# A change to a kernel

A Trainium2 kernel in raw Bass. Each change is traced through the code before it is run; then its result is given, and at the end why.

## The inputs

From the reference program:

~~~python
D_MODEL = 1024
BATCH = 1
SEQ = 256
DEPTH = 2
CTX_LEN = 256
GRID_W = 64
N_MIXERS = 2
N_HEADS = 16
N_KV_HEADS = 4
HEAD_DIM = D_MODEL // N_HEADS
KV_GROUP = N_HEADS // N_KV_HEADS
ROPE_PAIRS_PER_AXIS = HEAD_DIM // 4
ROPE_THETA = 10000.0
Q_BLOCK = 128
CONV_WIDTH = 31
CONV_PAD = CONV_WIDTH // 2
D_FF = (((8 * D_MODEL + 2) // 3 + 255) // 256) * 256
N_CONV_LAYERS = (DEPTH + N_MIXERS - 1) // N_MIXERS
N_ATTN_LAYERS = DEPTH // N_MIXERS
N_MOD = 6
EPS = 1e-6
HEAD_DIM_2 = 64
ROPE_DIMS = HEAD_DIM_2 // 4
ROPE_THETA_2 = 500000.0
CONV_W = 3
CONV_WIDTH_2 = 512
DIFF_HEADS = 4
DIFF_V_DIM = 2 * HEAD_DIM_2
NSA_HEADS = 8
NSA_GROUPS = 2
NSA_HPG = NSA_HEADS // NSA_GROUPS
CMP_BLOCK = 32
CMP_STRIDE = 16
SEL_BLOCK = 64
SEL_TOPK = 16
N_LOCAL_SEL = 2
WINDOW = 512
PHI_HIDDEN = 128
BRANCH_WIDTH = 512
N_BRANCHES = 3
D_FF_2 = 2816
ALPHA = (2 * DEPTH) ** 0.25
BETA = (8 * DEPTH) ** -0.25
LN_EPS = 1e-5
NEG = -1e30
BIG = 1e30
D_IN = sum(COL_SIZES)
def setup_inputs(seed=0):
    out = dict(first_inputs(seed))
    for name, value in second_inputs(seed + 1).items():
        if name != "x":
            out[name + "_2"] = value
    return out
def setup_inputs(seed=0):
    import zlib
    import numpy as np
    out = dict(_drawn_inputs(seed))
    spreads = {}
    factors = {'conv_b_pw1': 8.0,
     'conv_b_dw': 7.356,
     'conv_ln_b': 8.0,
     'conv_b_pw2': 6.771,
     'attn_q_g': 8.0,
     'attn_k_g': 8.0,
     'diff_subln_2': 8.0,
     'nsa_cmp_pos_2': 7.119,
     'ffn_conv_b_2': 6.073}
    for name, (base, spread) in spreads.items():
        noise = np.random.default_rng([zlib.crc32(name.encode()), seed]).standard_normal(out[name].shape)
        drawn = base * np.exp(spread * noise) if base else spread * noise
        out[name] = __import__('jax').numpy.asarray(drawn.astype(out[name].dtype))
    for name, factor in factors.items():
        out[name] = (out[name] * factor).astype(out[name].dtype)
    return out
~~~

## The kernel

This version passes the check below. Parts that the changes do not touch are left out, as marked.

~~~python
import numpy as np
from contextlib import ExitStack
import concourse.bass as bass
from concourse import mybir
F32 = mybir.dt.float32
F32R = mybir.dt.float32r
ACT = mybir.ActivationFunctionType
ALU = mybir.AluOpType
AX = mybir.AxisListType.X
D = 1024
T = 256
FT = 22
PIECE = 1024
NRAW = 7
NPIECE = 5
NTMP = 11
AHEAD = NPIECE - 1
# ... lines 18 to 22 left out
CONVW = 31
# ... lines 24 to 26 left out
CHUNKS = [(i, min(CHUNK, CONVW - i)) for i in range(0, CONVW, CHUNK)]
# ... lines 28 to 40 stand in the diff
def stream_blocks():
    b = []
    def group(tiles, k0=0, kt=8):
        for k in range(k0, k0 + kt):
# ... lines 45 to 58 stand in the diff
            run([(name, (l,), c0 + j * 128) for j in range(j0, j0 + n) for name, c0 in up], FIRST, then=() if j0 else then)
# ... lines 60 to 78 stand in the diff
        z(*[o + 128 * m for m in range(4) for o in (2048, 1536)], first=FIRST)
# ... lines 80 to 97 left out
    out, at = [], 0
# ... lines 99 to 105 left out
def vec_plan():
    off, at = {}, 0
    for name, n in (("c", 8), ("c_ctx", 8), ("b_mod", 96), ("norm_g", 64), ("conv_b_pw1", 16), ("conv_w_dw", 248),
# ... lines 109 to 111 left out
                    ("ffn_conv_w_2", 264), ("ffn_conv_b_2", 88), ("nsa_phi_w2_2", 512)):
# ... lines 113 to 119 stand in the diff
def const_plan():
    off, at = {}, 0
# ... lines 122 to 131 left out
    def sig(self, name, *points):
        if name not in self.sems:
            self.sems[name] = self.make(name)
        self.value[name] = self.value.get(name, 0) + 1
        for p in points:
            assert not self.final or self.point[p] == (name, self.value[name]), p
            assert self.final or p not in self.point, p
            self.point[p] = (name, self.value[name])
        return self.sems[name]
    def on(self, *point):
        if not self.final:
            return None, 0
        name, v = self.point[point]
        return self.sems[name], v
# ... lines 146 to 150 left out
    def wait_ge(self, s, v):
        if s is not None and v > self.got.get(id(s), 0):
            self.e.wait_ge(s, v)
            self.got[id(s)] = v
# ... lines 155 to 162 left out
        self.ev, self.bufs, self.turn, self.held, self.until, self.before = ev, {}, {}, {}, {}, {}
    def place(self, stage, name, kind, ids, aps):
        self.bufs[stage, name] = (kind, ids, aps)
        self.turn[stage, name] = 0
# ... lines 167 to 181 left out
    def at(self, key):
        if key not in self.until:
            return next(iter(self.until.values()))[1]
        return self.until[key][1]
def build(nc, wstream, vecs_d, const_d, xin, out):
# ... lines 187 to 193 left out
    stretch_end = {}
    for s, p in enumerate(split_of):
        stretch_end[s] = max(n for n in range(s, min(s + 40, len(split_of)))
                             if not any(q in israw for q in range(p, split_of[n])))
    blocks = [(at // PIECE, at % PIECE, blk[6], at % PIECE + blk[6] == PIECE, blk[0]) for at, blk in plan]
    ctx = ExitStack()
    with ctx:
        def sb(name, shape, dt=F32):
            return ctx.enter_context(nc.sbuf_tensor(name, shape, dt))
        raw = sb("raw", [128, NRAW, PIECE])
# ... lines 204 to 209 left out
        VEC = sb("VEC", [128, nvec])
        CON = sb("CON", [128, ncon])
# ... lines 212 to 218 stand in the diff
            held = [nc.sbuf_tensor(name, shape, dt) for name, shape, dt in specs]
# ... lines 220 to 231 left out
        banks = [ctx.enter_context(nc.psum_tensor(f"pb{i}", [128, 512], F32)) for i in range(8)]
        ev = Events(lambda name: ctx.enter_context(nc.semaphore(name)))
        sig, on, now = ev.sig, ev.on, ev.now
        s_raw = [ctx.enter_context(nc.semaphore(f"raw_landed{i}")) for i in range(NRAW)]
        s_vec, s_con, s_rest, s_x, s_out = (ctx.enter_context(nc.semaphore(n)) for n in (
            "vec_landed", "con_landed", "rest_landed", "x_landed", "out_landed"))
        vec_in, con_in, rest_in, x_in = (s_vec, 16), (s_con, 16), (s_rest, 32), (s_x, 32)
# ... lines 239 to 245 stand in the diff
        slots.place(0, "small", "small", range(8), [SM[:, 16 + 12 * i:28 + 12 * i] for i in range(8)])
        slots.place(-2, "pm", "bank", range(0, 5), [b[:, :] for b in banks[0:5]])
# ... lines 248 to 253 left out
        slots.place(0, "dg", "dg", range(3), [DG[:, i, :, :, :] for i in range(3)])
        slots.place(0, "rt", "rt", range(2), [rtb[:, i, :] for i in range(2)])
# ... lines 256 to 265 stand in the diff
            scratch(11 + 10 * l, fa=[7, 8], cp=[9], cr=[10])
# ... lines 267 to 271 left out
        def con(name, a=0, b=None, p0=0, p1=128):
            n = dict(CONSTS)[name]
            return CON[p0:p1, coff[name] + a:coff[name] + (n if b is None else b)]
        def vec(name, i=0, n=1):
            return VEC[:, voff[name] + i:voff[name] + i + n]
# ... lines 277 to 280 left out
        def H2(k):
            return Hh[:, k * 512:(k + 1) * 512], Hl[:, k * 512:(k + 1) * 512]
# ... lines 283 to 303 left out
        cmp_v = [MOD[0:15].rearrange("p a b c -> p (a b c)")[:, 0:128],
# ... lines 305 to 311 stand in the diff
            if ahead == AHEAD:
                return min(s + ahead, stretch_end[s])
            return min(s + ahead, len(split_of) - 1)
        def on_pool(s):
            tag = turn_tag.get(s, "")
# ... lines 317 to 349 left out
        def tensor(e):
# ... lines 351 to 361 left out
            def bank(ring, key, *until):
                for u in slots.take(part[0], ring, key, *until):
                    w.wait_ge(*u)
                return slots.at(key)
            def lin(keys, kt, src, n, xon, until=None):
                got = [bank("pm", ("lin",) + key, *(until(key) if until else [("ev",) + key])) for key in keys]
                for k in range(kt):
                    for ti, key in enumerate(keys):
                        p, o, last = block("w")
                        hi, lo = (x[:, turn_of[p] % NPIECE, o:o + 128] for x in (whi, wlo))
                        turn_tag.setdefault(turn_of[p], key[0])
                        for key_ in keys:
                            tile_turn[key_] = turn_of[p]
                        xh, xl = src(k)
                        dst = got[ti][:, 0:n]
                        w.wait_ge(*on("lo", p))
                        for point in xon(k):
                            w.wait_ge(*on(*point))
                        e.matmul(dst, hi, xh, start=k == 0, stop=False)
                        e.matmul(dst, hi, xl, start=False, stop=False)
                        i = e.matmul(dst, lo, xh, start=False, stop=k == kt - 1)
                        points = ([("wdone", p)] if last else []) + ([("lin",) + key] if k == kt - 1 else [])
                        if points:
                            i.then_inc(sig("pe_lin", *points), 1)
            def singles(keys, first, *a, **k):
                lin(keys[:first], *a, **k)
                for key in keys[first:]:
                    lin([key], *a, **k)
            def lin_tok(key, kind, n, tiles, src, xon, until):
                got = [bank("pm", ("lin", key, s), *until(s)) for s in range(tiles)]
                for k in range(8):
                    p, o, last = block(kind)
# ... lines 394 to 396 left out
                    xh, xl = src(k)
# ... lines 398 to 400 left out
                    for s in range(tiles):
# ... lines 402 to 404 left out
                        i = e.matmul(got[s][:, 0:n], xa, lo, start=False, stop=k == 7)
# ... lines 406 to 447 stand in the diff
                    i = e.matmul(b[:, c * parts:(c + 1) * parts], tile[:, c * 128:(c + 1) * 128], mean,
# ... lines 449 to 453 left out
                    i = e.matmul(b[32 * c:32 * c + 32, 0:n // 4], con("mean", 0, 32), tile[:, c * n // 4:(c + 1) * n // 4],
                                 start=start, stop=stop)
# ... lines 456 to 481 left out
            def x_sums(R, n):
                bank("pst", ("stat", R), ("root", R))
                for k in range(8):
# ... lines 485 to 519 stand in the diff
                w.wait_ge(*on("sq", "cv", k))
                quarters("cv", slots.at(("sq", "cv", k)), 512, first, last, ("sums", "cv") if last else ("xsum", "cv", k))
            w.wait_ge(*on("pad"))
            for ct in range(4):
                w.wait_ge(*on("u", 4 + ct))
            for i_ in range(CONVW + 1):
# ... lines 526 to 537 left out
# ... lines 538 to 545 stand in the diff
# ... lines 546 to 551 left out
                if i_ == 24:
                    bank("norm", ("stat", "cz"), ("rec", "cvm"))
                    bank("norm", ("stat", "cv"), ("cvar",))
# ... lines 555 to 573 stand in the diff
# ... lines 574 to 576 left out
            def ffn(l, parts, n, S, Yk):
                src = H2 if n == 512 else H1
                j0 = 0
                for pi, cnt in enumerate(parts):
                    ups = [("up", l, j0 + j, s) for j in range(cnt) for s in range(2)]
# ... lines 582 to 589 stand in the diff
                acc_sums(Yk, n)
# ... lines 591 to 628 left out
            for j in range(2, 8):
                q_lin(j)
                if j == 2:
                    for m in range(2):
                        kr = slots.at(("hr", ("k", m)))
                        w.wait_ge(*on("roped", ("k", m)))
                        for g in range(2):
                            b = bank("pt", ("dup", m, g), ("k1l", 2 * m + g))
                            e.matmul(b, con(f"dup{g}"), kr, start=True, stop=True).then_inc(sig("pe_rope", ("dup", m, g)), 1)
                w.wait_ge(*on("scaled", ("q", j - 2)))
# ... lines 639 to 645 stand in the diff
# ... lines 646 to 679 left out
            for n in range(37):
# ... lines 681 to 686 left out
                if n in (8, 12):
# ... lines 688 to 690 left out
                    e.matmul(b[:, 0:2], con("ones"), SM[:, lam_at[l]:lam_at[l] + 2], start=True, stop=True).then_inc(
                        sig("pe_stat", ("lamsum", l)), 1)
# ... lines 693 to 701 stand in the diff
            bite(1)
# ... lines 703 to 954 left out
        def scalar(e):
            w = Seen(e)
            nxt = [0]
            rows = []
            def hi_to(key, ahead=AHEAD):
                for s in range(nxt[0], reach(key, ahead) + 1):
                    p = split_of[s]
                    w.wait_ge(*landed(p))
                    if s >= NPIECE:
                        w.wait_ge(*on("wdone", split_of[s - NPIECE]))
                    e.activation(whi[:, s % NPIECE, :], raw[:, p % NRAW, :], ACT.Copy).then_inc(sig("act_hi", ("hi", p)), 1)
                    nxt[0] = s + 1
            def buf(stage, ring, key, *until):
                for u in slots.take(stage, ring, key, *until):
                    w.wait_ge(*u)
                return slots.at(key)
# ... lines 971 to 981 stand in the diff
                w.wait_ge(*on("sums", S))
                e.activation(t[:, 0:cols], slots.at(("stat", S))[:, 0:cols], ACT.Sqrt, bias=con(eps)).then_inc(
# ... lines 984 to 1001 left out
            def modulated(S, l, shift, segs, k):
                t = slots.at(("mt", S, k))
                w.wait_ge(*on("mod", l, 2 * shift))
                w.wait_ge(*on("mod", l, 2 * shift + 1))
# ... lines 1006 to 1009 left out
# ... lines 1010 to 1027 stand in the diff
                if k < 4:
                    hi_to(("pw1", 0), k - 2)
            w.wait_ge(*rest_in)
            for j in range(8):
                hi_to(("pw1", 2 * j))
                t = buf(1, "s", ("sg", j), ("ev", "pw1", 2 * j + 1))
                w.wait_ge(*on("lin", "pw1", 2 * j))
                e.activation(t, slots.at(("lin", "pw1", 2 * j)), ACT.Sigmoid, bias=vec("conv_b_pw1", 8 + j)).then_inc(
                    sig("act_ev", ("ev", "pw1", 2 * j)), 1)
                hi_to(("pw1", 2 * j + 1))
            def conv_square(k):
# ... lines 1039 to 1064 stand in the diff
            e.activation(t[:, 256:384], slots.at(("stat", "cz"))[:, 0:128], ACT.Square).then_inc(sig("act_root", ("cm2",)), 1)
# ... lines 1066 to 1084 stand in the diff
                    preload(ACT.Sqrt)
                y = Y[:, m * 512:(m + 1) * 512]
                w.wait_ge(*on("lin", "pw2", m))
                e.activation(y, slots.at(("lin", "pw2", m)), ACT.Identity, bias=vec("conv_b_pw2", m)).then_inc(
                    sig("act_ev", ("ev", "pw2", m)), 1)
                w.wait_ge(*on("ev", "pw2", m))
                acc_square(1, "y0", m, y)
            def residual(R, S, n, name):
# ... lines 1093 to 1100 stand in the diff
            for k in range(8):
                modulated("n1", 0, 3, 2, k)
            def ffn(l, parts, n, Yk, stage):
# ... lines 1104 to 1162 left out
            for j in range(8):
                hi_to(("q", j))
                head(("q", j), T)
                if j == 2:
                    for m in range(2):
                        for g in range(2):
                            w.wait_ge(*on("dup", m, g))
                            e.activation(K1h[:, 2 * m + g, :], slots.at(("dup", m, g)), ACT.Copy).then_inc(
                                sig("act_q", ("k1h", 2 * m + g)), 1)
                root(("q", j), 4, ("wide", ("q", j)))
                if j >= 2:
# ... lines 1174 to 1180 stand in the diff
                w.wait_ge(*on("lamsum", l))
                e.activation(SM[:, o + 4:o + 6], slots.at(("lamsum", l))[:, 0:2], ACT.Exp).then_inc(sig("act_lam", ("lamexp", l)), 1)
            for n in range(38):
# ... lines 1184 to 1200 left out
                if n >= 6 and n % 2 == 0:
# ... lines 1202 to 1204 left out
                    e.activation(Y[o:o + 64, j * T:(j + 1) * T], slots.at(("ao", h))[o:o + 64, 0:T], ACT.Copy).then_inc(
                        sig("act_o", ("ao_ev", h)), 1)
                    if h % 2:
# ... lines 1208 to 1214 stand in the diff
                    hi_to(("q", 7), (n - 20) // 2)
# ... lines 1216 to 1513 left out
                    j0 += cnt
        def vector(e):
            w = Seen(e)
            nxt = [0]
            def lo_to(key, ahead=AHEAD):
                for s in range(nxt[0], reach(key, ahead) + 1):
                    nxt[0] = s + 1
                    if on_pool(s):
                        continue
                    p = split_of[s]
                    i = s % NPIECE
                    w.wait_ge(*on("hi", p))
                    e.tensor_tensor(wlo[:, i, :], raw[:, p % NRAW, :], f32(whi[:, i, :]), ALU.subtract).then_inc(
                        sig("dve_lo", ("lo", p)), 1)
            def buf(stage, ring, key, *until):
                for u in slots.take(stage, ring, key, *until):
                    w.wait_ge(*u)
                return slots.at(key)
# ... lines 1532 to 1535 left out
            def acc_add(S, k, n):
                acc = slots.at(("acc", S))[:, 0:n]
# ... lines 1538 to 1540 left out
                points = [("accadd", S, k)] + ([("acc", S)] if k == 6 else [])
                e.tensor_tensor(acc, acc, slots.at(("sq", S, k))[:, 0:n], ALU.add).then_inc(sig("dve_acc", *points), 1)
# ... lines 1543 to 1546 left out
            def rec4(S, n):
# ... lines 1548 to 1560 stand in the diff
                for s in range(2):
                    i = e.scalar_tensor_tensor(out=MA[:, l, slot, s, :], in0=MOD[:, l, which * 8:which * 8 + 8, s], scalar=plus,
                                               in1=vec("norm_g", (l * 4 + gi) * 8, 8), op0=ALU.add, op1=ALU.mult)
                i.then_inc(sig("dve_mod", ("ma", l, slot)), 1)
            def modulated(S, R, l, slot, shift, segs, meanwhile=lambda k: None):
                stage = 1 if segs == 2 else 4
# ... lines 1567 to 1627 left out
# ... lines 1628 to 1635 stand in the diff
            modulated("n0", "x0", 0, 0, 0, 2, lambda k: lo_to(("pw1", 0), k - 2) if k < 4 else None)
# ... lines 1637 to 1639 left out
            def tap(n=1):
                for k, i in taps[:n]:
# ... lines 1642 to 1644 left out
                    points = [("tap", k, i)] + ([("cv", k)] if i == CONVW - 1 else [])
# ... lines 1646 to 1660 left out
                e.scalar_tensor_tensor(out=U[:, j, :, PAD:PAD + T], in0=two(slots.at(("lin", "pw1", 2 * j + 1))),
                                       scalar=vec("conv_b_pw1", j), in1=two(t), op0=ALU.add, op1=ALU.mult).then_inc(
                    sig("dve_u", ("u", j), ("ev", "pw1", 2 * j + 1)), 1)
# ... lines 1664 to 1674 left out
# ... lines 1675 to 1684 stand in the diff
# ... lines 1685 to 1687 left out
# ... lines 1688 to 1704 stand in the diff
                    sig("dve_x", ("ctm", k)), 1)
# ... lines 1706 to 1725 stand in the diff
# ... lines 1726 to 1729 left out
                    for j in range(j0, j0 + cnt):
# ... lines 1731 to 1735 left out
                        e.tensor_tensor(t, slots.at(("lin", "up", l, j, 1))[:, 0:n], t, ALU.mult).then_inc(
# ... lines 1737 to 1744 stand in the diff
                        lo_to(("down", l, pi, m))
                        if pi:
                            y = Y[:, m * 512:m * 512 + n]
                            w.wait_ge(*on("lin", "down", l, pi, m))
                            w.wait_ge(*on("ev", "down", l, pi - 1, m))
                            e.tensor_tensor(y, slots.at(("lin", "down", l, pi, m))[:, 0:n], y, ALU.add).then_inc(
                                sig("dve_y", ("ev", "down", l, pi, m)), 1)
                        if pi == len(parts) - 1 and m > 1:
                            acc_add(Yk, m - 1, n)
# ... lines 1754 to 1764 stand in the diff
# ... lines 1765 to 1838 left out
            for n in range(36):
# ... lines 1840 to 1847 left out
                    e.tensor_tensor(pl, slots.at(("at", m)).rearrange("p (s q) -> p s q", s=4), f32(ph), ALU.subtract).then_inc(
                        sig("dve_att", ("pl", m)), 1)
# ... lines 1850 to 1860 left out
# ... lines 1861 to 1867 stand in the diff
            for m in range(8):
                lo_to(("wo", m))
                if m > 1:
# ... lines 1871 to 1880 stand in the diff
# ... lines 1881 to 1977 left out
                    e.tensor_tensor(a, slots.at(("lin", "ya", l, j, 1))[:, 0:T], a, ALU.mult).then_inc(
                        sig("dve_ya", ("ev", "ya", l, j, 1)), 1)
# ... lines 1980 to 1990 left out
                    e.tensor_tensor(a, slots.at(("lin", "ya", l, j, 2))[:, 0:T], c, ALU.mult).then_inc(
                        sig("dve_ya", ("ev", "ya", l, j, 2)), 1)
# ... lines 1993 to 2099 left out
                        e.scalar_tensor_tensor(out=t2 if br else mg, in0=gt, scalar=1.0, in1=slots.at(("lin",) + key)[:, 0:T],
                                               op0=ALU.add, op1=ALU.mult).then_inc(sig("dve_y", ("ev",) + key), 1)
# ... lines 2102 to 2118 left out
                        e.tensor_tensor(ysl(m), slots.at(("lin",) + keys[m])[:, 0:T], ysl(m), ALU.add).then_inc(
                            sig("dve_y", ("ev",) + keys[m], ("cent", l, F, m)), 1)
# ... lines 2121 to 2244 left out
                    j0 += cnt
        def gpsimd(e):
            w = Seen(e)
            nxt = [0]
            def lo_to(key, ahead=AHEAD):
                for s in range(nxt[0], reach(key, ahead) + 1):
                    nxt[0] = s + 1
                    if not on_pool(s):
                        continue
                    p = split_of[s]
                    i = s % NPIECE
                    w.wait_ge(*on("hi", p))
                    e.tensor_tensor(wlo[:, i, :], raw[:, p % NRAW, :], f32(whi[:, i, :]), ALU.subtract).then_inc(
                        sig("pool_lo", ("lo", p)), 1)
# ... lines 2259 to 2279 left out
                    i = e.tensor_scalar(dg[:, :, n, :], con("blocks").rearrange("p (o m) -> p o m", o=1).broadcast_to((128, 4, 32)),
                                        -1.0, None, ALU.mult)
# ... lines 2282 to 2355 left out
def const_array():
    off, n = const_plan()
    c = np.zeros((128, n), np.float32)
    def put(name, a):
        c[:, off[name]:off[name] + a.shape[1]] = a
    i = np.arange(128)
# ... lines 2362 to 2368 stand in the diff
    put("mean128", np.full((128, 128), 1.0 / 128))
# ... lines 2370 to 2407 left out
    def put(name, m):
        v[:m.shape[0], off[name]:off[name] + m.shape[1]] = m
# ... lines 2410 to 2429 left out
    for at, (kind, name, idx, r0, c0, n, width) in plan:
        dst = w[at // PIECE, :, at % PIECE:at % PIECE + n]
# ... lines 2432 to 2442 left out
def kernel(**inputs):
# ... lines 2444 to 2455 left out
    aps = [nc.dram_tensor(n, v.shape, F32, kind="ExternalInput").ap() for n, v in arrays.items()]
# ... lines 2457 to 2461 left out
~~~

## The check

Each version is built for the chip and then run in the instruction-level simulator with its race detector on. The run must end, and the outputs must be finite and agree with the reference within bounds. A version can fail by a data race, a semaphore race, a deadlock, NaN or inf, wrong values, a read of memory that it has not written, or a refusal by the build. The simulator fills memory that was never written with NaN and refuses most reads of bytes that still belong to an earlier tile.

## Change 1, to the kernel above

~~~diff
--- before.py
+++ after.py
@@ -28,13 +28,9 @@
 FFN0 = [8, 7, 7]
 FFN1 = [11, 11]
 FIRST = 4
-MOD_S = [(0, 0), (0, 1), (0, 2), (0, 3)]
-MOD_C = [(0, 4), (0, 5), (0, 6), (0, 7), (0, 8)]
-MOD_N = [(0, 9), (0, 10)]
-MOD_F = [(0, 11), (1, 0), (1, 1)]
-MOD_A = [(1, 2), (1, 3)]
-MOD_T = [(1, 4), (1, 5), (1, 6), (1, 7), (1, 8), (1, 9)]
-MOD_G = [(1, 10), (1, 11)]
+MODS = {"S": (0, 4), "C": (4, 4), "N": (8, 2), "F": (10, 3), "A": (13, 3), "T0": (16, 1), "T1": (17, 1), "T2": (18, 1),
+        "T3": (19, 1), "T4": (20, 1), "T5": (21, 1), "G": (22, 2)}
+MOST = 4
 EARLY = [("kc",), ("kdup", 0), ("kdup", 1), ("vc",), ("values",), ("nq", 0), ("nq", 1), ("nq", 2), ("nq", 3),
          ("hidden", 0), ("hidden", 1)]
 LATE = [("ya", j) for j in range(4)] + [("gate", m) for m in range(16)]
@@ -45,14 +41,15 @@
             b.extend(("w", name, idx, k * 128, c0, 128, 128) for name, idx, c0 in tiles)
     def run(tiles, first, k0=0, kt=8, then=()):
         group(tiles[:first], k0, kt)
-        mod(then)
+        mod(*then)
         for t in tiles[first:]:
             group([t], k0, kt)
     def cols(name, idx, c0, n, width):
         b.extend(("w", name, idx, k * 128, c0, n, width) for k in range(8))
-    def mod(groups):
-        for l, g in groups:
-            b.extend(("raw", "w_mod", (l,), k * 128, g * 512, 512, 512) for k in range(8))
+    def mod(*names):
+        for name in names:
+            for g in range(MODS[name][0], sum(MODS[name])):
+                b.extend(("raw", "w_mod", (g // 12,), k * 128, g % 12 * 512, 512, 512) for k in range(8))
     def ffn(up, down, l, parts, then=()):
         j0 = 0
         for n in parts:
@@ -60,19 +57,18 @@
             run([(down, (l,), m * 128) for m in range(8)], FIRST, j0, n)
             j0 += n
     w13 = (("ffn_w1", 0), ("ffn_w3", 0))
-    mod(MOD_S)
+    mod("S")
     run([("conv_w_pw1", (0,), (o + j) * 128) for j in range(8) for o in (8, 0)], FIRST)
-    mod(MOD_C)
-    mod(MOD_N)
-    run([("conv_w_pw2", (0,), m * 128) for m in range(8)], FIRST)
-    ffn(w13, "ffn_w2", 0, FFN0, MOD_F)
+    mod("C")
+    run([("conv_w_pw2", (0,), m * 128) for m in range(8)], FIRST, then=["N"])
+    ffn(w13, "ffn_w2", 0, FFN0, ["F"])
     run([("attn_wk", (0,), m * 128) for m in range(2)], 2)
     cols("attn_wv", (0,), 0, 256, 256)
-    mod(MOD_A)
+    mod("A")
     run([("attn_wq", (0,), m * 128) for m in range(8)], 1)
-    mod(MOD_T)
+    mod("T0", "T1", "T2", "T3", "T4", "T5")
     run([("attn_wo", (0,), m * 128) for m in range(8)], FIRST)
-    ffn(w13, "ffn_w2", 1, FFN1, MOD_G)
+    ffn(w13, "ffn_w2", 1, FFN1, ["G"])
     for l in range(2):
         def z(*tiles, first=1):
             run([("w_in_2", (l,), c0) for c0 in tiles], first)
@@ -113,7 +109,7 @@
         off[name] = at
         at += n
     return off, at
-CONSTS = (("eps6", 1), ("eps5", 1), ("pick", 2), ("quad", 4), ("ident", 128), ("mean", 128), ("blocks", 32), ("ones", 128),
+CONSTS = (("eps6", 1), ("eps5", 1), ("quad", 4), ("ident", 128), ("mean", 128), ("blocks", 32), ("ones", 128),
           ("mean4", 128), ("mean128", 128),
           ("mean64", 128), ("rot1", 128), ("rot2", 128), ("dup0", 128), ("dup1", 128), ("cos1", 256), ("sin1", 256),
           ("cos2", 256), ("sin2", 256), ("causal", 256), ("cmpadd", 30), ("cmpok", 30))
@@ -212,7 +208,7 @@
         MOD = sb("MOD", [128, 2, 48, 2])
         MA = sb("MA", [128, 2, 4, 2, 8])
         SM = sb("SM", [128, 256])
-        csz = sb("csz", [128, 8, 32])
+        csz = sb("csz", [128, 8, 32 + 2 * (MOST - 1)])
         tmpb = sb("tmpb", [128, NTMP, 512])
         rtb = sb("rtb", [128, 2, T])
         def overlay(*specs):
@@ -239,7 +235,7 @@
         def landed(p):
             return s_raw[p % NRAW], 16 * (p // NRAW + 1)
         slots = Slots(ev)
-        slots.place(0, "pm", "bank", range(0, 5), [b[:, :] for b in banks[0:5]])
+        slots.place(0, "pm", "bank", [2, 3, 4, 1, 0], [banks[i][:, :] for i in (2, 3, 4, 1, 0)])
         slots.place(0, "pt", "bank", range(5, 7), [b[:, :] for b in banks[5:7]])
         slots.place(0, "pst", "bank", [7], [banks[7][:, :]])
         slots.place(0, "root", "root", range(3), [SM[:, 218 + 8 * i:226 + 8 * i] for i in range(3)])
@@ -256,10 +252,10 @@
         def scratch(stage, **rings):
             for name, ids in rings.items():
                 slots.place(stage, name, "tmp", ids, [tmpb[:, i, :] for i in ids])
-        scratch(1, row=[0, 1], sq=[2, 3], acc=[4], t=[5, 6, 7], s=[8, 9, 10])
+        scratch(1, row=[0], sq=[1, 2, 3], acc=[4], t=[5, 6, 7], s=[8, 9, 10])
         scratch(2, hr=[1, 2, 3, 4, 7, 8], hq=[9, 10], wide=[5, 6])
         scratch(3, row=[0], p=[7, 8, 9, 10])
-        scratch(4, row=[0, 1], sq=[2, 3], acc=[4], t=[5, 6, 7], s=[8, 9, 10])
+        scratch(4, row=[0], sq=[1, 2, 3], acc=[4], t=[5, 6, 7], s=[8, 9, 10])
         for l in range(2):
             scratch(9 + 10 * l, r=[2, 3, 4, 5, 6, 7, 8, 9, 10])
             scratch(10 + 10 * l, r=[0, 1], kb=[2, 3], gl=[4], p=[5, 6, 7], aT=[8, 9], dsq=[10])
@@ -305,7 +301,6 @@
                  MA[0:15].rearrange("p a b c d -> p (a b c d)")[:, 0:128]]
         PC = Y[0:15, 0:2048].rearrange("p (h q) -> p h q", h=8)
         lam_at = (112, 208)
-        MOD_AT = {"S": MOD_S, "C": MOD_C, "N": MOD_N, "F": MOD_F, "A": MOD_A, "T": MOD_T, "G": MOD_G}
         tile_turn, turn_tag = {}, {}
         def reach(key, ahead):
             s = tile_turn[key]
@@ -406,42 +401,47 @@
                         points = ([("wdone", p)] if last and s == tiles - 1 else []) + ([("lin", key, s)] if k == 7 else [])
                         if points:
                             i.then_inc(sig("pe_lin", *points), 1)
-            def mod_half(l, g, half):
-                if half == 0:
+            def mod_half(name, m, half):
+                first, n = MODS[name]
+                if m == half == 0:
                     w.wait_ge(*on("sil"))
-                    bank("pst" if (l, g) in MOD_T else "pm", ("mod", l, g), ("row", l, g))
-                dst = slots.at(("mod", l, g))
+                    bank("pst" if name[0] == "T" else "pm", ("mod", name), ("row", name))
+                dst = slots.at(("mod", name))
                 pieces = []
                 for q in range(2):
                     pieces.append(block("raw")[0])
                     block("raw")
                 w.wait_ge(*landed(pieces[0]))
                 w.wait_ge(*landed(pieces[1]))
+                o = 2 * (MOST - 1 - m)
+                last = m == n - 1 and half == 1
                 for c in range(4):
                     p = pieces[c // 2]
-                    i = e.matmul(dst[32 * c:32 * c + 32, :], csz[:, 4 * half + c, :], raw[:, p % NRAW, (c % 2) * 512:(c % 2 + 1) * 512],
-                                 start=half == 0, stop=half == 1)
+                    i = e.matmul(dst[32 * c:32 * c + 32, :], csz[:, 4 * half + c, o:o + 32],
+                                 raw[:, p % NRAW, (c % 2) * 512:(c % 2 + 1) * 512], start=m == half == 0, stop=last)
                     if c % 2:
-                        points = [("wdone", p)] + ([("modmm", l, g)] if half and c == 3 else [])
+                        points = [("wdone", p)] + ([("modmm", name)] if last and c == 3 else [])
                         i.then_inc(sig("pe_mod", *points), 1)
-            def feed(name):
-                pend.extend((l, g, half) for l, g in MOD_AT[name] for half in range(2))
+                if last:
+                    ends.append(name)
+            def feed(*names):
+                pend.extend((name, m, half) for name in names for m in range(MODS[name][1]) for half in range(2))
             def bite(n):
-                for l, g, half in pend[:n]:
-                    mod_half(l, g, half)
-                    if half:
-                        ends.append((l, g))
+                for name, m, half in pend[:n]:
+                    mod_half(name, m, half)
                 del pend[:n]
-            def mod_tr(n=99):
-                for l, g in ends[:n]:
-                    t = slots.at(("row", l, g))
-                    b = bank("pm", ("modtr", l, g), ("mod", l, g))
+            def mod_tr(ring="pm"):
+                for name in ends[:1]:
+                    n = MODS[name][1]
+                    t = slots.at(("row", name))
+                    b = bank(ring, ("modtr", name), ("mods", name))
                     w.wait_ge(*con_in)
-                    w.wait_ge(*on("row", l, g))
+                    w.wait_ge(*on("row", name))
                     for j in range(4):
-                        i = e.matmul(b[:, 2 * j:2 * j + 2], t[:, j * 128:(j + 1) * 128], con("pick"), start=True, stop=True)
-                    i.then_inc(sig("pe_mod", ("modtr", l, g)), 1)
-                del ends[:n]
+                        i = e.matmul(b[:, 2 * n * j:2 * n * (j + 1)], t[:, j * 128:(j + 1) * 128], con("blocks", 0, 2 * n),
+                                     start=True, stop=True)
+                    i.then_inc(sig("pe_mod", ("modtr", name)), 1)
+                del ends[:1]
             def sums(key, tile, b, n, start, stop, point, mat="mean", parts=1):
                 mean = con(mat)[:, 0:128:128 // parts]
                 for c in range(n // 128):
@@ -485,35 +485,20 @@
                     w.wait_ge(*on("sq", R, k))
                     quarters(R, slots.at(("sq", R, k)), n, k == 0, k == 7, ("sums", R) if k == 7 else ("xsum", R, k))
                     bite(1)
-                    if k in (5, 6):
-                        mod_tr(1)
+                mod_tr()
             def hx(S):
                 return lambda k: [("xh", S, k), ("xl", S, k)]
             feed("S")
             bite(4)
             acc_sums("x0", 512)
-            mod_tr(1)
             bite(2)
             widen("x0", 512, ("mt", "n0", 7))
-            mod_tr(1)
             bite(2)
             mod_tr()
             singles([("pw1", 2 * j + s) for j in range(8) for s in range(2)], FIRST, 8, H2, 512, hx("n0"))
             feed("C")
             part[0] = -1
             got = [bank("conv", ("conv", r), ("fin", 4 + r)) for r in range(4)]
-            mods = bank("mods", ("modtrs",), ("mods",))
-            taken = []
-            def mod_cols(n=99):
-                for l, g in ends[:n]:
-                    t = slots.at(("row", l, g))
-                    w.wait_ge(*on("row", l, g))
-                    for j in range(4):
-                        o = 8 * len(taken) + 2 * j
-                        i = e.matmul(mods[:, o:o + 2], t[:, j * 128:(j + 1) * 128], con("pick"), start=True, stop=True)
-                    i.then_inc(sig("pe_mod", ("modtr", l, g)), 1)
-                    taken.append(g)
-                del ends[:n]
             def norm_sums(k, first, last):
                 w.wait_ge(*on("fin", k))
                 quarters("cz", Y[:, k * 512:(k + 1) * 512], 512, first, last, ("zsum", k))
@@ -538,8 +523,9 @@
                 elif q == CHUNK - 1:
                     i.then_inc(sig("pe_conv", ("dgused", c)), 1)
                 if i_ % 3 == 2 and i_ < 30:
-                    mod_cols(1)
                     bite(1)
+                    if i_ == 29:
+                        mod_tr("mods")
                 if i_ == 8:
                     bank("norm", ("stat", "cs"), ("root", "cs"))
                     w.wait_ge(*on("cv", 0))
@@ -555,19 +541,21 @@
                     norm_sums(0, True, False)
                     norm_sums(1, False, False)
             feed("N")
-            mod_cols(1)
-            bite(2)
             norm_sums(2, False, False)
             norm_sums(3, False, False)
-            bite(2)
+            bite(1)
             for k in range(4, 8):
                 norm_sums(k, False, k == 7)
-            mod_cols()
+            bite(1)
             part[0] = 0
             r = slots.at(("root", "cv"))
             widen("cv", 512, ("ctm", 7), r=r[:, 0:128])
             widen("cvm", 512, ("ct", 7), r=r[:, 128:256])
-            singles([("pw2", m) for m in range(8)], FIRST, 8, H2, 512, hx("cn"))
+            bite(2)
+            lin([("pw2", m) for m in range(FIRST)], 8, H2, 512, hx("cn"))
+            mod_tr("pst")
+            for m in range(FIRST, 8):
+                lin([("pw2", m)], 8, H2, 512, hx("cn"))
             acc_sums("y0", 512)
             feed("F")
             bite(1)
@@ -582,8 +570,6 @@
                     lin(ups[:FIRST], 8, src, n, hx(S))
                     for u in ups[FIRST:]:
                         lin([u], 8, src, n, hx(S))
-                        if u[3]:
-                            mod_tr(1)
                     singles([("down", l, pi, m) for m in range(8)], FIRST, cnt, lambda k: hid(l, k, n), n,
                             lambda k: [("hidl", l, j0 + k)])
                     j0 += cnt
@@ -639,7 +625,7 @@
                 rope(("q", j - 2), slots.at(("hr", ("q", j - 2)))[:, 0:T], "rot1")
                 head_spread(("q", j - 1), T)
                 head_sums(("q", j), T)
-            feed("T")
+            feed("T0", "T1", "T2", "T3", "T4", "T5")
             bite(1)
             head_spread(("q", 7), T)
             w.wait_ge(*on("scaled", ("q", 6)))
@@ -693,9 +679,8 @@
                 if n % 2:
                     bite(1)
                 if n % 4 == 1:
-                    mod_tr(1)
-            bite(99)
-            mod_tr()
+                    mod_tr()
+            assert not pend and not ends
             singles([("wo", m) for m in range(8)], FIRST, 8, Q1, T, lambda k: [("otl", k)])
             acc_sums("y2", T)
             feed("G")
@@ -971,11 +956,10 @@
             def preload(func):
                 w.wait_ge(*con_in)
                 e.activation(SM[:, 255:256], con("eps6"), func)
-            def row(stage, name, g):
-                l, q = MOD_AT[name][g]
-                t = buf(stage, "row", ("row", l, q), ("modtr", l, q))
-                w.wait_ge(*on("modmm", l, q))
-                e.activation(t, slots.at(("mod", l, q)), ACT.Copy).then_inc(sig("act_mod", ("row", l, q)), 1)
+            def row(stage, name):
+                t = buf(stage, "row", ("row", name), ("modtr", name))
+                w.wait_ge(*on("modmm", name))
+                e.activation(t, slots.at(("mod", name)), ACT.Copy).then_inc(sig("act_mod", ("row", name)), 1)
             def root(S, cols, until, eps="eps6"):
                 t = buf(0, "root", ("root", S), until)
                 w.wait_ge(*con_in)
@@ -1010,18 +994,15 @@
                 i.then_inc(sig("act_x", ("xh", S, k)), 1)
             w.wait_ge(*vec_in)
             w.wait_ge(*on("zero"))
-            e.activation(csz[:, :, 0:2], vec("c", 0, 16).rearrange("p (s k) -> p k s", s=2), ACT.Silu).then_inc(
+            e.activation(csz[:, :, 2 * MOST - 2:2 * MOST], vec("c", 0, 16).rearrange("p (s k) -> p k s", s=2), ACT.Silu).then_inc(
                 sig("act_mod", ("sil",)), 1)
             preload(ACT.Sqrt)
             w.wait_ge(*x_in)
             for k in range(8):
                 acc_square(1, "x0", k, X[:, 0:2, k, :], two)
-            row(1, "S", 0)
-            row(1, "S", 1)
             root4("x0", 512)
             preload(ACT.Sigmoid)
-            row(1, "S", 2)
-            row(1, "S", 3)
+            row(1, "S")
             hi_to(("pw1", 0), -3)
             for k in range(8):
                 modulated("n0", 0, 0, 2, k)
@@ -1039,26 +1020,20 @@
                 t = buf(1, "sq", ("sq", "cv", k), ("sums", "cv") if k == 7 else ("xsum", "cv", k))
                 w.wait_ge(*on("fin", k))
                 e.activation(t, Y[:, k * 512:(k + 1) * 512], ACT.Square).then_inc(sig("act_sq", ("sq", "cv", k)), 1)
-            row(1, "C", 0)
+            preload(ACT.Sqrt)
             t = buf(1, "s", ("root", "cs"), ("spread", "cs"))
             w.wait_ge(*on("sums", "cs"))
             e.activation(t[:, 0:128], slots.at(("stat", "cs"))[:, 0:128], ACT.Copy, scale=4.0).then_inc(
                 sig("act_root", ("root", "cs"), ("rec", "cs")), 1)
-            row(1, "C", 1)
             t = buf(1, "s", "shift", ("conv", 3), ("fin", 3))
             w.wait_ge(*on("spread", "cs"))
             e.activation(t, slots.at(("spread", "cs")), ACT.Copy).then_inc(sig("act_ev", ("shift",)), 1)
-            row(1, "C", 2)
             conv_square(0)
             conv_square(1)
-            row(1, "C", 3)
-            row(1, "C", 4)
-            preload(ACT.Sqrt)
-            row(1, "N", 0)
-            conv_square(2)
-            conv_square(3)
-            row(1, "N", 1)
-            for k in range(4, 8):
+            hi_to(("pw1", 15), 1)
+            row(1, "C")
+            hi_to(("pw1", 15), 4)
+            for k in range(2, 8):
                 conv_square(k)
             t = buf(1, "s", ("root", "cv"), ("spread", "cvm"))
             w.wait_ge(*on("sums", "cv"))
@@ -1066,19 +1041,15 @@
             w.wait_ge(*on("cvar"))
             e.activation(t[:, 0:128], t[:, 0:128], ACT.Sqrt, bias=con("eps6")).then_inc(sig("act_root", ("root", "cv")), 1)
             preload(ACT.Silu)
-            def conv_hi(k):
-                w.wait_ge(*on("csl", k))
-                e.activation(H2(k)[0], slots.at(("ct", k)), ACT.Copy).then_inc(sig("act_x", ("xh", "cn", k)), 1)
             for k in range(8):
                 t = slots.at(("ct", k))
                 w.wait_ge(*on("ct", k))
                 e.activation(t, t, ACT.Silu, bias=vec("conv_ln_b", k), scale=vec("conv_ln_g", k)).then_inc(
                     sig("act_x", ("csl", k)), 1)
-                if k:
-                    conv_hi(k - 1)
-                if k < 5:
-                    hi_to(("pw1", 15), k + 1)
-            conv_hi(7)
+                w.wait_ge(*on("csl", k))
+                e.activation(H2(k)[0], t, ACT.Copy).then_inc(sig("act_x", ("xh", "cn", k)), 1)
+                if k == 1:
+                    row(1, "N")
             for m in range(8):
                 hi_to(("pw2", m))
                 if m == 6:
@@ -1093,8 +1064,8 @@
                 root4(S, n)
                 for k in range(8):
                     x_square(R, k, n)
-                    if k in (2, 4, 7) and (2, 4, 7).index(k) < len(MOD_AT[name]):
-                        row(1 if n == 512 else 4, name, (2, 4, 7).index(k))
+                    if k == 5:
+                        row(1 if n == 512 else 4, name)
                 root4(R, n)
             residual("r0", "y0", 512, "F")
             preload(ACT.Silu)
@@ -1174,7 +1145,7 @@
                     q_hi(j - 2)
             preload(ACT.Exp)
             q_hi(6)
-            row(3, "T", 0)
+            row(3, "T0")
             q_hi(7)
             def lam_exp(l):
                 o = lam_at[l]
@@ -1208,7 +1179,7 @@
                         w.wait_ge(*on("ao_ev", h))
                         e.activation(Q1(j)[0], Y[:, j * T:(j + 1) * T], ACT.Copy).then_inc(sig("act_o", ("oth", j)), 1)
                 if n % 4 == 3 and n // 4 < 5:
-                    row(3, "T", n // 4 + 1)
+                    row(3, f"T{n // 4 + 1}")
                 if n in (8, 12):
                     lam_exp(n // 4 - 2)
                 if n >= 22 and n % 2 == 0 and n < 32:
@@ -1548,13 +1519,15 @@
                 t = slots.at(("root", S))[:, 0:n // 4]
                 w.wait_ge(*on("root", S))
                 e.reciprocal(t, t).then_inc(sig("dve_rec", ("rec", S)), 1)
-            def mod_add(l, g):
-                bm = vec("b_mod", l * 48 + 4 * g, 4).rearrange("p (j o) -> p j o", o=1).broadcast_to((128, 4, 2))
+            def mod_add(name):
+                g0, n = MODS[name]
+                new = slots.at(("modtr", name))[:, 0:8 * n].rearrange("p (j g s) -> p j g s", j=4, g=n)
+                bm = vec("b_mod", 4 * g0, 4 * n).rearrange("p (g j o) -> p j g o", g=n, o=1).broadcast_to((128, 4, n, 2))
+                dst = MOD[:, :, :, :].rearrange("p l a s -> p (l a) s")[:, 4 * g0:4 * (g0 + n), :]
                 w.wait_ge(*vec_in)
-                w.wait_ge(*on("modtr", l, g))
-                e.tensor_tensor(MOD[:, l, 4 * g:4 * g + 4, :],
-                                slots.at(("modtr", l, g))[:, 0:8].rearrange("p (j s) -> p j s", j=4), bm, ALU.add).then_inc(
-                    sig("dve_mod", ("mod", l, g)), 1)
+                w.wait_ge(*on("modtr", name))
+                e.tensor_tensor(dst.rearrange("p (g j) s -> p j g s", g=n), new, bm, ALU.add).then_inc(
+                    sig("dve_mod", ("mods", name), *[("mod", g // 12, g % 12) for g in range(g0, g0 + n)]), 1)
             def mod_scale(l, slot, which, gi, plus):
                 w.wait_ge(*on("mod", l, 2 * which))
                 w.wait_ge(*on("mod", l, 2 * which + 1))
@@ -1628,8 +1601,7 @@
             for k in range(1, 7):
                 acc_add("x0", k, 512)
             rec4("x0", 512)
-            for g in range(4):
-                mod_add(0, g)
+            mod_add("S")
             mod_scale(0, 0, 1, 0, 1.0)
             w.wait_ge(*x_in)
             lo_to(("pw1", 0), -3)
@@ -1675,10 +1647,14 @@
             tap(len(taps))
             shift(2)
             shift(3)
+            lo_to(("pw1", 15), 2)
+            mod_add("C")
             for r in range(4):
                 w.wait_ge(*on("conv", r))
                 e.tensor_scalar(Y[:, (4 + r) * 512:(5 + r) * 512], slots.at(("conv", r)), vec("conv_b_dw", 4 + r), None,
                                 ALU.add).then_inc(sig("dve_y", ("fin", 4 + r)), 1)
+            mod_scale(0, 1, 2, 1, 0.0)
+            lo_to(("pw1", 15), 4)
             t = slots.at(("root", "cv"))
             z = slots.at(("stat", "cz"))[:, 0:128]
             w.wait_ge(*on("cm2"))
@@ -1688,17 +1664,10 @@
             e.reciprocal(t[:, 0:128], t[:, 0:128]).then_inc(sig("dve_rec", ("rec", "cv")), 1)
             w.wait_ge(*on("rec", "cv"))
             e.tensor_tensor(t[:, 128:256], z, t[:, 0:128], ALU.mult).then_inc(sig("dve_rec", ("rec", "cvm")), 1)
-            l, q = MOD_N[-1]
-            w.wait_ge(*on("modtr", l, q))
-            e.tensor_tensor(MOD[:, 0, 16:44, :], slots.at(("modtrs",))[:, 0:56].rearrange("p (j s) -> p j s", j=28),
-                            vec("b_mod", 16, 28).rearrange("p (j o) -> p j o", o=1).broadcast_to((128, 28, 2)), ALU.add).then_inc(
-                sig("dve_mod", ("mods",), *[("mod",) + g for g in MOD_C + MOD_N]), 1)
-            mod_scale(0, 1, 2, 1, 0.0)
-            mod_scale(0, 2, 4, 2, 1.0)
             def conv_lo(k):
                 w.wait_ge(*on("xh", "cn", k))
                 e.tensor_tensor(H2(k)[1], slots.at(("ct", k)), f32(H2(k)[0]), ALU.subtract).then_inc(sig("dve_x", ("xl", "cn", k)), 1)
-            for k in range(8):
+            def conv_scaled(k):
                 t = buf(1, "t", ("ct", k), ("xl", "cn", k))
                 w.wait_ge(*on("spread", "cv"))
                 e.tensor_tensor(t, Y[:, k * 512:(k + 1) * 512], slots.at(("spread", "cv")), ALU.mult).then_inc(
@@ -1706,20 +1675,22 @@
                 w.wait_ge(*on("spread", "cvm"))
                 w.wait_ge(*on("ctm", k))
                 e.tensor_tensor(t, t, slots.at(("spread", "cvm")), ALU.subtract).then_inc(sig("dve_x", ("ct", k)), 1)
-                if k:
-                    conv_lo(k - 1)
-                if k < 5:
-                    lo_to(("pw1", 15), k + 1)
-            conv_lo(7)
+            conv_scaled(0)
+            for k in range(8):
+                if k < 7:
+                    conv_scaled(k + 1)
+                conv_lo(k)
             for m in range(8):
                 lo_to(("pw2", m))
                 if m > 1:
                     acc_add("y0", m - 1, 512)
+                if m == 5:
+                    mod_add("N")
+                    mod_scale(0, 2, 4, 2, 1.0)
             residual("r0", "y0", 0, 1, 2)
-            for l, q in MOD_F[:2]:
-                mod_add(l, q)
+            mod_add("F")
             modulated("n1", "r0", 0, 2, 3, 2)
-            def ffn(l, parts, n, Yk, mods):
+            def ffn(l, parts, n, Yk):
                 j0 = 0
                 for pi, cnt in enumerate(parts):
                     def low(j):
@@ -1737,8 +1708,6 @@
                             sig("dve_hid", ("fm", l, j), ("ev", "up", l, j, 1)), 1)
                         if j > j0:
                             low(j - 1)
-                        if pi == 0 and 2 <= j < 2 + len(mods):
-                            mod_add(*mods[j - 2])
                     low(j0 + cnt - 1)
                     lo_to(("up", l, j0 + cnt - 1, 1), 5)
                     for m in range(8):
@@ -1754,11 +1723,10 @@
                     j0 += cnt
                     if pi < len(parts) - 1:
                         lo_to(("down", l, pi, 7), 5)
-            ffn(0, FFN0, 512, "y1", MOD_F[2:])
+            ffn(0, FFN0, 512, "y1")
             mod_scale(0, 3, 5, 3, 0.0)
             residual("r1", "y1", 0, 3, 2)
-            for l, q in MOD_A:
-                mod_add(l, q)
+            mod_add("A")
             mod_scale(1, 0, 1, 0, 1.0)
             modulated("n2", "r1", 1, 0, 0, 2)
             def widen(key, n):
@@ -1861,7 +1829,7 @@
                 if n in (9, 13):
                     lam_end(n // 4 - 2)
                 if n % 4 == 2 and n // 4 < 6:
-                    mod_add(*MOD_T[n // 4])
+                    mod_add(f"T{n // 4}")
             w.wait_ge(*on("oth", 7))
             e.tensor_tensor(Q1(7)[1], Y[:, 7 * T:8 * T], f32(Q1(7)[0]), ALU.subtract).then_inc(sig("dve_q", ("otl", 7)), 1)
             mod_scale(1, 1, 2, 1, 0.0)
@@ -1871,10 +1839,9 @@
                     acc_add("y2", m - 1, T)
             mod_scale(1, 2, 4, 2, 1.0)
             residual("r2", "y2", 1, 1, 1)
-            for l, q in MOD_G:
-                mod_add(l, q)
+            mod_add("G")
             modulated("n3", "r2", 1, 2, 3, 1)
-            ffn(1, FFN1, T, "y3", [])
+            ffn(1, FFN1, T, "y3")
             lo_to(("down", 1, 1, 7), 5)
             mod_scale(1, 3, 5, 3, 0.0)
             residual("r3", "y3", 1, 3, 1, False)
@@ -2362,7 +2329,6 @@
     put("ident", np.eye(128))
     put("quad", (i[:, None] // 32 == np.arange(4)[None, :]) / 32.0)
     put("blocks", (i[:, None] % 32 == np.arange(32)[None, :]).astype(np.float32))
-    put("pick", (i[:, None] % 32 == np.arange(2)[None, :]).astype(np.float32))
     put("ones", np.ones((128, 128)))
     put("mean", np.full((128, 128), 1.0 / 1024))
     put("mean4", np.full((128, 128), 1.0 / 512))
~~~

### Trace

1. Hunks, in order.
- `MODS` replaces seven lists of groups, and `MOST = 4` is added.
- `mod(*names)` streams groups `g // 12`, `g % 12`. N moves from before pw2 to after pw2's first four tiles.
- `CONSTS` loses `pick`.
- `csz` grows to 38 columns per chunk. The "pm" ring at stage 0 takes banks 2, 3, 4, 1, 0.
- Scratch stages 1 and 4: `row=[0]`, `sq=[1, 2, 3]`.
- Tensor: `mod_half` accumulates a whole name in one bank, `mod_tr` transposes it with `blocks`, and the bites move.
- Scalar: one `row` per name, and new `hi_to(("pw1", 15), 1)` and `hi_to(("pw1", 15), 4)`.
- Vector: `mod_add(name)`, `lo_to(("pw1", 15), 2)` and `lo_to(("pw1", 15), 4)`, and a reordered cn loop.
- The constant array loses `pick`.

2. Does `MODS` cover all 24 groups? S is 0-3, C 4-7, N 8-9, F 10-12, A 13-15, T0-T5 16-21, G 22-23. That is 4+4+2+3+3+6+2 = 24, each once. F crosses the layer at 12, and `g // 12`, `g % 12` handles it. Closed.

3. Is the packed accumulation right? Silu is written at `csz[:, :, 6:8]`. For m=0, `o = 6`, so stationary columns 0 and 1 hold it. For m=1, `o = 4` gives columns 2 and 3; for m=3, `o = 0` gives columns 6 and 7. `start=m == half == 0` is true only for m=0 and half=0; after that each column strip adds, with zeros in the other groups' rows. The strips `dst[32*c:32*c+32]` are separate quadrants, whose bits the Trainium skill's PSUM page describes as cleared per bank and quadrant, so four starts do not clear one another. The zero fill of the wider `csz` is on left-out lines; the activation still waits on `("zero",)`.

4. Does the transpose match `mod_add`? `blocks[p, r]` is 1 where `p % 32 == r`, so output column `2*n*j + 2*m + s` sums the four strips. `mod_add` reads `(j g s)`. The bias is `(g j o)` from `4*g0`, and the destination is `(g j) s` from the same place. For F: columns 0:24, MOD rows 40:52. The indices agree.

5. Can raw blocks be taken ahead of pw2's blocks? Tensor calls `bite(1)`, `bite(1)`, `bite(2)` for N before `lin([("pw2", m) for m in range(FIRST)], ...)`, while the stream has pw2's first four tiles earlier. `block(kind)` takes a kind, and the F bites likewise precede the up tiles that stand before them in the stream. Order by kind is possible, but the raw ring must hold the earlier pieces meanwhile, so that needs counting.

6. Piece numbers, at 1024 columns each. S: 4 groups x 8 x 512 is 16 pieces, 0-15. pw1: 16 tiles, 16-31, turns s=0-15. C: 16 pieces, 32-47. pw2's first four tiles: 4 pieces, 48-51, turns s=16-19. N: 8 pieces, 52-59. The ring has `NRAW = 7` slots, piece p in `p % NRAW`. Piece 55 reuses the slot of 48, 56 that of 49, 57 that of 50, 58 that of 51, 59 that of 52. So the second half of N's transfers (56-59) needs turns 17, 18 and 19 split out of raw. Each split is a `hi` activation on scalar and a `lo` subtraction that waits on `("hi", p)`.

7. Which scalar lines split turns 16-19 before N is needed? `tile_turn[("pw1", 15)]` is 15. `hi_to(("pw1", 15), 1)`: ahead is 1, not `AHEAD`, so reach is 16, and turn 16 is split. Then comes `row(1, "C")`, then `hi_to(("pw1", 15), 4)`. `AHEAD = NPIECE - 1` is 5 - 1 = 4, so this call meets `if ahead == AHEAD:` and returns `min(15 + 4, stretch_end[15])`.

8. What is `stretch_end[15]`? It is the largest n with no raw piece in `range(split_of[15], split_of[n])`. For n=15 the range is empty. For n=16 it runs 31 to 48 and includes C's raw pieces 32-47. So the value is 15, and `hi_to(..., 4)` emits nothing, as `nxt` is already 17. In the old code the argument ran 1, 2, 3, 4, 5: the 4 did nothing, and 5 then carried on. Turns 17-19 now have no `hi` here.

9. Where does turn 17 get its `hi`? The next scalar call is `hi_to(("pw2", 0))`, i.e. `for m in range(8): hi_to(("pw2", m))`. Between stand `conv_square(2..7)`, the roots, and the cn loop with `if k == 1: row(1, "N")`. `row` waits `on("modmm", "N")`, signalled by N's last half, which waits for pieces 58 and 59 to land.

10. The cycle: scalar at `row(1, "N")` needs tensor's last N half; that needs raw pieces 56-59; piece 56 needs the slot of piece 49, held until turn 17 is split; turn 17's `hi` is queued on scalar behind `row(1, "N")`. ScalarE's queue is strict FIFO by the Trainium skill's PSUM page, so nothing passes it. This holds whichever engine does the `lo`.

11. Is something stuck earlier? Vector runs `lo_to(("pw1", 15), 2)`, reach 17, before the `fin` 4-7 writes. If turn 17 is not given to the pool (the tag test is on left-out lines), vector waits on `("hi", p)` of turn 17, while scalar waits in `conv_square(4)` on `("fin", 4)` from vector. The same missing `hi` then closes a cycle sooner. Either way there is no progress.

12. Remaining places, briefly. `row=[0]` holds one tile until `("modtr", name)`, and `row` takes that key. The `sq` ring gains slot 1, taken from `row`, so the two stay disjoint. `pick` has no visible reader left. `csz` grows by 8 x 6 x 4 = 192 bytes a partition, while `pick` frees 8. No second fault comes out of these.

13. Weighing. The packing arithmetic and layouts hold. The missing splits of turns 17-19, caused by the argument 4 equalling `AHEAD`, stop scalar, tensor and the raw transfers on every schedule, before any output is written. The forecast is a hang.

Verdict before the run: it deadlocks (chance of passing: 4 in 100).

### Result

The version deadlocked.

~~~text
DeadlockException: Deadlock detected!
simulate(): machine quiescent with 64 timeline(s) still parked — deadlock:
  core 0 I-10857: parked on SemWait { wait: SyncWait { sync_type: semaphore, id: 139, ant_name: Some("dve_y"), wait_mode: sem_ge_imm, wait_value: Some(5), wait_reg: None }, receive_overhead_ns: 29 }
  core 0 I-1349: parked on SemWait { wait: SyncWait { sync_type: semaphore, id: 139, ant_name: Some("dve_y"), wait_mode: sem_ge_imm, wait_value: Some(5), wait_reg: None }, receive_overhead_ns: 8 }
  core 0 I-164: parked on SemWait { wait: SyncWait { sync_type: semaphore, id: 135, ant_name: Some("dve_lo"), wait_mode: sem_ge_imm, wait_value: Some(18), wait_reg: None }, receive_overhead_ns: 0 }
[cut]
~~~

## Trying a fix

Steps 8 and 11 found it. The `dve_lo` 18 awaited by I-164 is likely turn 17's `lo`; the `dve_y` 5 awaited by I-10857 and I-1349 is likely `("fin", 4)`. Vector's `lo_to(("pw1", 15), 4)` has the same slip for turns 18 and 19. The message is cut.

~~~diff
--- before.py
+++ after.py
@@ -1033,5 +1033,5 @@
             hi_to(("pw1", 15), 1)
             row(1, "C")
-            hi_to(("pw1", 15), 4)
+            hi_to(("pw1", 14), 5)
             for k in range(2, 8):
                 conv_square(k)
@@ -1655,5 +1655,5 @@
                                 ALU.add).then_inc(sig("dve_y", ("fin", 4 + r)), 1)
             mod_scale(0, 1, 2, 1, 0.0)
-            lo_to(("pw1", 15), 4)
+            lo_to(("pw1", 14), 5)
             t = slots.at(("root", "cv"))
             z = slots.at(("stat", "cz"))[:, 0:128]
~~~

`("pw1", 14)` has turn 14, and 5 is not `AHEAD`, so both calls reach turn 19 and stop before turn 20, whose piece 60 lies behind N. Pieces 49 to 51 need 42 to 44, which are consumed before `row(1, "C")` ends. Turns 17 to 19 need turns 12 to 14 done. Slots for pieces 56 to 58 then come free. The main risk is a later fault in the packed groups that the deadlock hid. Chance of passing: 83 in 100.

The patched version passed the check.

The patched version passed in the simulator and was not run on a chip. That confirms that the scalar and vector calls together end the deadlock; neither was tried alone. The patch cures the fault with the same turns 17 to 19, and gives up nothing of the change. `reach` still clamps an explicit 4: `hi_to(("q", 7), (n - 20) // 2)` meets it at `n` 28, and the 5 at `n` 30 makes up for it.

## Why change 1 failed

In `reach`, 4 means the default: an explicit `ahead` equal to `AHEAD` is clamped, while 3 or 5 is not. Before the change N stood ahead of all of pw2 in the stream, so no wait on N needed a split of pw2's pieces, and both engines followed the empty 4 with a 5 in their cn loops; so it did no harm. By the code and the strict FIFO that the Trainium skill's PSUM page states for ScalarE and VectorE, a chip would hang too (not run).

The trace in hindsight. The forecast was right. Steps 7 and 8 decided it. The cycle of step 10 stands in the code, but the run likely did not get that far: scalar likely parks earlier, in `conv_square(4)`, on `("fin", 4)`, since `dve_y` stands short of 5. Step 11 gave that sooner cycle, leaving the choice of engine open; `dve_lo` 18 likely settles that vector had turn 17, as turns 0-17 make 18 splits if none go to the pool. The zero fill in step 3 and the pool's tag test in step 11 rested on left-out lines. The pass of the patched version bears out the packing of steps 3 and 4, for the simulator only.

To carry over. When calls get a new explicit look-ahead, compare each number with any value the callee treats as a default, and check that the producing engine issues every split the consuming engine waits for before it waits itself on work that needs that split.
